# A change to a kernel

A Trainium2 kernel in raw Bass for eight cores. Each change is traced through the code before it is run; then its result is given, and at the end why.

## The inputs

From the reference program:

~~~python
D_MODEL = 1024
BATCH = 4
SEQ = 4096
DEPTH = 1
HEAD_DIM = 64
FOX_HEADS = 8
NSA_HEADS = 8
NSA_KV_GROUPS = 2
NSA_REP = NSA_HEADS // NSA_KV_GROUPS
CMP_BLOCK = 32
CMP_STRIDE = 16
CMP_HIDDEN = 256
SLC_BLOCK = 64
SLC_TOPK = 16
WINDOW = 512
Q_BLOCK = 128
REL_BUCKETS = 32
REL_MAX_DIST = 128
D_FF = 4 * D_MODEL
RMS_EPS = 1e-6
NEG_INF = -1e30
FORCED_SCORE = 1e4
SCALE = HEAD_DIM ** -0.5
FOX_W = FOX_HEADS * HEAD_DIM
NSA_W = NSA_HEADS * HEAD_DIM
KV_W = NSA_KV_GROUPS * HEAD_DIM
IN_SPLITS = (FOX_W, FOX_W, FOX_W, FOX_HEADS,
             NSA_W, KV_W, KV_W, KV_W, KV_W, KV_W, KV_W, 3 * NSA_HEADS,
             D_MODEL, D_MODEL)
IN_WIDTH = sum(IN_SPLITS)
def setup_inputs(seed: int = 0) -> dict:
    key = jax.random.key(seed)
    ks = jax.random.split(key, 20)
    def w(k, shape, fan_in):
        return jax.random.normal(k, shape, jnp.float32) * fan_in ** -0.5
    def gain(k, shape):
        return 1.0 + 0.05 * jax.random.normal(k, shape, jnp.float32)
    nrm = lambda k, shape: jax.random.normal(k, shape, jnp.float32)
    L = DEPTH
    return {
        "x": nrm(ks[0], (BATCH, SEQ, D_MODEL)),
        "rel_bias_table": 0.5 * nrm(ks[1], (REL_BUCKETS, NSA_HEADS)),
        "g_attn": gain(ks[2], (L, D_MODEL)),
        "w_in": w(ks[3], (L, D_MODEL, IN_WIDTH), D_MODEL),
        "b_forget": 3.0 + 0.5 * nrm(ks[4], (L, FOX_HEADS)),
        "cmp_pe_k": 0.5 * nrm(ks[5], (L, CMP_BLOCK, HEAD_DIM)),
        "cmp_w1_k": w(ks[6], (L, CMP_BLOCK * HEAD_DIM, CMP_HIDDEN), CMP_BLOCK * HEAD_DIM),
        "cmp_w2_k": w(ks[7], (L, CMP_HIDDEN, HEAD_DIM), CMP_HIDDEN),
        "cmp_pe_v": 0.5 * nrm(ks[8], (L, CMP_BLOCK, HEAD_DIM)),
        "cmp_w1_v": w(ks[9], (L, CMP_BLOCK * HEAD_DIM, CMP_HIDDEN), CMP_BLOCK * HEAD_DIM),
        "cmp_w2_v": w(ks[10], (L, CMP_HIDDEN, HEAD_DIM), CMP_HIDDEN),
        "w_br_fox": w(ks[11], (L, FOX_W, D_MODEL), FOX_W),
        "w_br_nsa": w(ks[12], (L, NSA_W, D_MODEL), NSA_W),
        "w_out": w(ks[13], (L, D_MODEL, D_MODEL), D_MODEL),
        "g_mlp": gain(ks[14], (L, D_MODEL)),
        "w_ff1": w(ks[15], (L, D_MODEL, D_FF), D_MODEL),
        "w_ff2": w(ks[16], (L, D_FF, D_MODEL), D_FF),
        "g_final": gain(ks[17], (D_MODEL,)),
    }
~~~

## The kernel

This version passes the check below. Parts that the changes do not touch are left out, as marked.

~~~python
import math
import contextlib
import numpy as np
import concourse.bass as bass
import concourse.mybir as mybir
from concourse.bass_utils import run_bass_kernel_spmd
F32 = mybir.dt.float32
BF16 = mybir.dt.bfloat16
ALU = mybir.AluOpType
AF = mybir.ActivationFunctionType
AX = mybir.AxisListType
SCALE = 0.125
EPS = 1e-6
BIG = 30000.0
class Sig:
    def __init__(self, nc, st, name, known, noted):
        self.sem = st.enter_context(nc.semaphore(name))
        self.n = 0
        self.known = known.get(name)
        self.noted = noted.setdefault(name, {})
    def up(self, key=None, by=1):
        self.n += by
        self.noted[key] = self.n
        return self.sem, by
    def at(self, key=None):
        return self.sem, 1 if self.known is None else self.known[key]
    def last(self):
        return self.sem, self.n
def _rel_bucket(dist):
    n = np.maximum(dist, 0)
    nf = np.maximum(n, 16).astype(np.float32)
    log_b = 16 + (np.log(nf / np.float32(16)) / np.float32(math.log(128 / 16)) * np.float32(16)).astype(np.int32)
    return np.where(n < 16, n, np.minimum(log_b, 31)).astype(np.int64)
def _onehot_dist(dist, valid):
    oh = np.zeros((32, dist.size), np.float32)
    b = _rel_bucket(dist)
    idx = np.nonzero(valid)[0]
    oh[b[idx], idx] = 1.0
    return oh
def _onehot_or_off(dist, valid):
    return np.concatenate([_onehot_dist(dist, valid), (~valid).astype(np.float32)[None, :]], axis=0)
def swap_tiles(a, par):
    if par == 0:
        return a
    v = a.reshape(*a.shape[:-1], -1, 2, 128)
    return v[..., ::-1, :].reshape(a.shape)
# ... lines 47 to 71 left out
        cur = qpos // 64
# ... lines 73 to 75 left out
        add = np.where(forced, 1e4, np.where(valid, 0.0, -1.0)).astype(np.float32)
# ... lines 77 to 82 left out
IN_SHAPES = dict(
# ... lines 84 to 92 left out
    def push(step):
        pend.append(step)
        while sum(s[0] == "pv" for s in pend) > 3:
            yield pend.pop(0)
            while pend and pend[0][0] == "fin":
                ended.add(pend[0])
                yield pend.pop(0)
    def flush():
        while pend:
            ended.add(pend[0])
            yield pend.pop(0)
# ... lines 104 to 137 left out
    def tail(g):
        while ("fin", g, "slc") not in ended:
            yield None
        yield None
        yield None
        yield ("o_tr", g)
        yield None
        yield None
        yield ("o_out", g)
        yield None
    def advance(gen, n):
        for _ in range(n):
            for step in gen:
                if step is None:
                    break
                yield step
    def drain(gen):
        for step in gen:
            if step is not None:
                yield step
    def branch(g, ph, tiles, filler, pace):
        for ti, j in enumerate(tiles):
            if ph == "fox":
                yield ("vp", g, j)
            yield ("qk", g, ph, j, ti)
            yield ("exp", g, ph, j)
            pace[1] += pace[0]
            yield from advance(filler, int(pace[1]))
            pace[1] -= int(pace[1])
            yield from push(("pv", g, ph, j, ti))
        yield from push(("fin", g, ph))
# ... lines 169 to 177 left out
        def next_steps(g=g):
            if g > 0:
                yield from tail(g - 1)
            if g < 15:
                yield from cmp_steps(g + 1)
# ... lines 183 to 197 left out
def units_of(g):
    return list(range(2 * g + 2)), [j for j in range(2 * g - 4, 2 * g + 2) if j >= 0], list(range(2 * g + 2))
FOX_COL = [(h % 2) * 512 + (h // 2) * 128 for h in range(8)]
NSA_COL = [h * 128 for h in range(8)]
def build(nc, known):
    noted = {}
    with contextlib.ExitStack() as st:
        _program(nc, st, known, noted)
    return noted
def _program(nc, st, known, noted):
    D = {k: nc.dram_tensor(k, list(v), F32, kind="ExternalInput").ap() for k, v in IN_SHAPES.items()}
    out = nc.dram_tensor("out", [2048, 1024], F32, kind="ExternalOutput").ap()
    ebs_w = nc.dram_tensor("ebs_w", [8 * 128, 1536], BF16, kind="Internal")
    ebs_s = nc.dram_tensor("ebs_s", [8 * 128, 768], BF16, kind="Internal")
    q_dram = nc.dram_tensor("q_own", [8, 128, 8, 256], BF16, kind="Internal").ap()
    h_dram = nc.dram_tensor("h_own", [8, 128, 8, 256], BF16, kind="Internal").ap()
    ARENA_BYTES = 212800
    arena = st.enter_context(nc.sbuf_tensor("arena", [128, ARENA_BYTES // 2], BF16))
    pairs = [st.enter_context(nc.psum_tensor(f"pair{i}", [128, 1024], F32)) for i in range(4)]
    class Alloc:
        def __init__(self, lo, hi):
            self.lo, self.hi, self.cur = lo, hi, lo
        def get(self, free_shape, dt):
            nel = int(np.prod(free_shape))
            nb = nel * (4 if dt == F32 else 2)
            nb = (nb + 63) // 64 * 64
            off = self.cur
            self.cur += nb
            assert self.cur <= self.hi, ("arena overflow", self.cur, self.hi)
            v = arena[:, off // 2:(off + nel * (4 if dt == F32 else 2)) // 2]
            if dt == F32:
                v = v.bitcast(F32)
            if len(free_shape) == 2:
                v = v.rearrange("p (a b) -> p a b", a=free_shape[0])
            elif len(free_shape) == 3:
                v = v.rearrange("p (a b c) -> p a b c", a=free_shape[0], b=free_shape[1])
            return v
    def bank(i, dt=F32):
        b = pairs[i // 2][:, (i % 2) * 512:(i % 2) * 512 + 512]
        return b if dt == F32 else b.bitcast(BF16)
    def sig(name):
        return Sig(nc, st, name, known, noted)
    A0 = Alloc(0, ARENA_BYTES)
    identb = A0.get([128], BF16)
# ... lines 242 to 245 left out
    EPS_AP = A0.get([1], F32)
    ONE_AP = A0.get([1], F32)
    misc_end = A0.cur
    KF = A0.get([4, 4096], BF16)
    VF = A0.get([32, 8, 65], BF16)
# ... lines 251 to 253 left out
    VS = A0.get([32, 2, 65], BF16)
    KW = A0.get([4096], BF16)
    VW = A0.get([32, 2, 65], BF16)
    NCt = A0.get([32, 8], F32)
    NCB = A0.get([17, 8], F32)
    KCc = A0.get([256], BF16)
    VCA = A0.get([2, 2, 64], BF16)
# ... lines 261 to 263 left out
    AT_ = Alloc(misc_end, misc_end + 32768)
# ... lines 265 to 273 left out
    AW = Alloc(R0, R0 + 32768)
    WKV = AW.get([8, 1800], BF16)
# ... lines 276 to 280 left out
    AA = Alloc(ebw_lo, ARENA_BYTES)
    WQ = AA.get([8, 1048], BF16)
# ... lines 283 to 285 left out
    FLOG = AA.get([32, 8], F32)
# ... lines 287 to 305 left out
    OT = Alloc(R0, ebw_lo).get([8, 2048], BF16)
    AE = Alloc(ebw_lo, ARENA_BYTES)
    EBW = AE.get([6, 8, 128], BF16)
    EBS = AE.get([3, 8, 128], BF16)
    QF = [AE.get([4, 128], BF16) for _ in range(2)]
    QA = [AE.get([8, 128], BF16) for _ in range(2)]
# ... lines 312 to 315 left out
    EV = AE.get([8, 65], F32)
# ... lines 317 to 333 left out
    PN = AE.get([128], BF16)
    vma = [AE.get([128], F32) for _ in range(2)]
    AF1 = Alloc(misc_end, R0)
    WG = AF1.get([8, 2048], BF16)
    WBF = AF1.get([4, 1024], BF16)
    WBN = AF1.get([4, 1024], BF16)
    AF1.cur = max(AF1.cur, kf_end)
    hT4 = [AF1.get([8, 512], BF16) for _ in range(2)]
# ... lines 342 to 345 left out
    f1_end = AF1.cur
    gfr = AF1.get([1024], F32)
    AFM = Alloc(ebw_lo, ARENA_BYTES)
    MT = AFM.get([8, 2048], BF16)
    WO = AFM.get([8, 1024], BF16)
    xt2 = [AFM.get([1024], F32) for _ in range(2)]
    AF2 = Alloc(misc_end, f1_end)
    ATt = AF2.get([32, 512], BF16)
    x1s = AF2.get([4, 1024], F32)
    FF1 = [AFM.get([8, 512], BF16)] + [AF2.get([8, 512], BF16) for _ in range(2)]
    h2T = AF2.get([8, 512], BF16)
    AF3 = Alloc(AF1.cur, ebw_lo)
    FF2 = [AF3.get([4, 1024], BF16) for _ in range(3)]
    xn2 = [AF3.get([1024], BF16) for _ in range(2)]
    ss2 = [AF3.get([1], F32) for _ in range(2)]
    rs2 = [AF3.get([1], F32) for _ in range(2)]
    sqr = [AF3.get([512], F32) for _ in range(2)]
    oto = [AF3.get([1024], F32) for _ in range(2)]
    CONV = {}
    conv_jobs = []
    for nm, (r_, c_) in (("wg", (1024, 2048)), ("wbf", (512, 1024)), ("wbn", (512, 1024)), ("wo", (1024, 1024)),
                         ("wf1", (1024, 4096)), ("wf2", (4096, 1024))):
        dst = nc.dram_tensor(nm + "_bf", [r_, c_], BF16, kind="Internal").ap()
# ... lines 369 to 380 left out
    xo_v = D["xo"].rearrange("(j p) n -> j p n", p=128)
    wg_v = CONV["wg"].rearrange("(c p) n -> p c n", p=128)
    wf1_v = CONV["wf1"].rearrange("(c p) n -> p c n", p=128)
    wf2_v = CONV["wf2"].rearrange("(c p) n -> p c n", p=128)
    gat_b = gat.rearrange("p (d o) -> p d o", o=1).broadcast_to([128, 8, 128])
    gml_b = gml.rearrange("p (d o) -> p d o", o=1).broadcast_to([128, 8, 128])
    ORDER = list(slot_order())
# ... lines 388 to 400 left out
    ld_wb, ld_wo, ld_gfr = sig("ld_wb"), sig("ld_wo"), sig("ld_gfr")
    ld_x2 = [sig(f"ld_x2{i}") for i in range(2)]
    ld_f1 = [sig(f"ld_f1{i}") for i in range(3)]
    ld_f2 = [sig(f"ld_f2{i}") for i in range(3)]
    st_out = [sig(f"st_out{i}") for i in range(2)]
    a_step, v_step = sig("a_step"), sig("v_step")
# ... lines 407 to 410 left out
    f_mm, g_wo, g_tr, g_f1, g_f2 = sig("f_mm"), sig("g_wo"), sig("g_tr"), sig("g_f1"), sig("g_f2")
# ... lines 412 to 414 left out
    f_ga, f_gb, g_rs, g_sq, h_sq, h_rs = sig("f_ga"), sig("f_gb"), sig("g_rs"), sig("g_sq"), sig("h_sq"), sig("h_rs")
# ... lines 416 to 420 left out
    f_t, g_x1, g_hT, g_at, h_x1, h_o = sig("f_t"), sig("g_x1"), sig("g_hT"), sig("g_at"), sig("h_x1"), sig("h_o")
    e_vpP, e_pmP, k_bf, e_onw, o_nb, f_mt, g_xn = (sig("e_vpP"), sig("e_pmP"), sig("k_bf"), sig("e_onw"), sig("o_nb"), sig("f_mt"),
                                                   sig("g_xn"))
    def fm_out(stl, n):
        return (a_fmA if n in (1, 3, 7, 9, 11, 13, 15, 16) else a_fmD).at((stl, n))
    def vp_done(g, j):
        return (e_vpD if j % 2 == 0 else e_vpP).at((g, j))
    def scores(u):
        return pairs[place[u] % 2]
    def branch_before(g, ph):
        return {"fox": (g - 1, "slc"), "win": (g, "fox"), "slc": (g, "win")}[ph]
    def sp(e):
# ... lines 433 to 493 left out
        for stl in range(2):
            for i in range(2):
                e.dma_start(out=hT4[stl][:, :, i * 256:i * 256 + 256], in_=h_dram[2 * stl + i]).then_inc(*ld_h[stl].up((stl, i), 16))
        e.wait_ge(*o_out.at(15))
        e.dma_start(out=WO[:, :, :], in_=CONV["wo"].rearrange("(c p) n -> p c n", p=128)).then_inc(*ld_wo.up("wo", 16))
        e.dma_start(out=gfr, in_=D["gfin"].partition_broadcast(128)[:, 0, :]).then_inc(*ld_gfr.up("gfr", 16))
        for j in range(2):
            e.dma_start(out=xt2[j], in_=xo_v[j]).then_inc(*ld_x2[j].up(j, 16))
        for d in range(8):
            e.dma_start(out=FF1[0][:, d, :], in_=wf1_v[:, d, 0:512]).then_inc(*ld_f1[0].up((0, d), 16))
        for stl in range(2, 4):
            e.wait_ge(*f_mm.at((stl - 2, 7, 1)))
            for i in range(2):
                e.dma_start(out=hT4[stl % 2][:, :, i * 256:i * 256 + 256], in_=h_dram[2 * stl + i]).then_inc(*ld_h[stl % 2].up((stl, i), 16))
        e.wait_ge(*f_mt.at((3, 7)))
        e.wait_ge(*f_mm.at((3, 7, 3)))
        for stl in range(4):
            for tt in range(4):
                j = stl * 4 + tt
                if j >= 2:
                    e.wait_ge(*g_x1.at((j - 2, 1)))
                    e.dma_start(out=xt2[j % 2], in_=xo_v[j]).then_inc(*ld_x2[j % 2].up(j, 16))
            for fc in range(8):
                n = stl * 8 + fc
                if n >= 3:
                    e.wait_ge(*g_f1.at((n - 3, 3)))
                if n > 0:
                    for d in range(8):
                        e.dma_start(out=FF1[n % 3][:, d, :], in_=wf1_v[:, d, fc * 512:(fc + 1) * 512]).then_inc(*ld_f1[n % 3].up((n, d), 16))
            for fc in range(8):
                n = stl * 8 + fc
                if n >= 3:
                    e.wait_ge(*g_f2.at(n - 3))
                for q4 in range(4):
                    e.dma_start(out=FF2[n % 3][:, q4, :], in_=wf2_v[:, fc * 4 + q4, :]).then_inc(*ld_f2[n % 3].up((n, q4), 16))
            for tt in range(4):
                j = stl * 4 + tt
                e.wait_ge(*h_o.at(j))
                e.dma_start(out=out[j * 128:(j + 1) * 128, :], in_=oto[j % 2]).then_inc(*st_out[j % 2].up(j, 16))
        e.wait_ge(*st_out[0].at(14))
        e.wait_ge(*st_out[1].at(15))
    def pool(e):
        e.dma_start(out=identb, in_=D["ident"][:, :]).then_inc(*ld_const.up("ident", 16))
        e.dma_start(out=mb[0], in_=D["mb0"][:, :]).then_inc(*ld_const.up("mb0", 16))
        e.dma_start(out=mb[1], in_=D["mb1"][:, :]).then_inc(*ld_const.up("mb1", 16))
# ... lines 539 to 546 left out
        for stl in range(8):
# ... lines 548 to 569 left out
        for s in ORDER:
# ... lines 571 to 601 left out
            elif kind == "fin" and s[2] == "win":
                e.wait_ge(*k_on.at((g, 1)))
                e.wait_ge(*e_fin.at((g, "win")))
                e.tensor_tensor(onw, onc[g % 2], onw, ALU.add).then_inc(*e_onw.up(g))
            elif kind == "fin" and s[2] == "slc":
                e.wait_ge(*e_fin.at((g, "slc")))
                e.wait_ge(*e_onw.at(g))
                if g > 0:
                    e.wait_ge(*o_tr.at(g - 1))
                e.tensor_tensor(onb, onw, ons, ALU.add).then_inc(*o_nb.up(g))
        for stl in range(4):
            for c in range(8):
                tsl = slice(stl * 512, (stl + 1) * 512)
                e.wait_ge(*f_t.at((stl, c, 1)))
                e.tensor_tensor(MT[:, c, tsl], t1, t2, ALU.add).then_inc(*f_mt.up((stl, c)))
        for j in range(16):
            e.wait_ge(*g_rs.at(j))
            e.tensor_scalar(xn2[j % 2], x1s[:, j % 4, :], rs2[j % 2], 1.0, ALU.mult, ALU.mult).then_inc(*g_xn.up(j))
    def act(e):
# ... lines 621 to 623 left out
        for n in range(3):
            e.wait_ge(*t_w.at(("w", n)))
            e.activation(roww[0:8, n * 512:(n + 1) * 512], bank(n + 1)[0:8, 0:512], AF.Exp).then_inc(*t_x.up(("w", n)))
        for n in range(2):
            w_ = 512 if n == 0 else 256
            e.wait_ge(*t_w.at(("s", n)))
            e.activation(rows_[0:8, n * 512:n * 512 + w_], bank(n + 4)[0:8, 0:w_], AF.Exp).then_inc(*t_x.up(("s", n)))
        for stl in range(8):
            for tt in range(4):
# ... lines 633 to 675 left out
        for s in ORDER:
# ... lines 677 to 691 left out
            elif kind == "c_exp":
# ... lines 693 to 698 left out
                for rr in range(2):
                    r = pr * 2 + rr
                    e.activation(sb[:, r, 0:ncol], bank(6 + pr)[:, rr * 256:rr * 256 + ncol], AF.Exp, scale=SCALE,
                                 accum_out=lsum[:, grp * 4 + r:grp * 4 + r + 1]).then_inc(*k_ex.up((g, grp, r)))
        for stl in range(4):
            for c in range(8):
                n = stl * 8 + c
                if n > 0:
                    e.wait_ge(*f_t.at(((n - 1) // 8, (n - 1) % 8, 1)))
                e.wait_ge(*f_mm.at((stl, c, 0)))
                e.activation(sga, bank(0)[:, 0:512], AF.Sigmoid).then_inc(*f_ga.up((stl, c)))
                e.wait_ge(*f_mm.at((stl, c, 1)))
                e.activation(sgb, bank(1)[:, 0:512], AF.Sigmoid).then_inc(*f_gb.up((stl, c)))
        for stl in range(4):
            for tt in range(4):
                j = stl * 4 + tt
                b = j % 2
                e.wait_ge(*g_x1.at((j, 1)))
                if j == 0:
                    e.wait_ge(*f_mt.at((3, 7)))
                if j >= 2:
                    e.wait_ge(*g_tr.at(j - 2))
                e.activation(xn2[b], x1s[:, tt, :], AF.Square, accum_out=ss2[b]).then_inc(*a_step.up(("g", j)))
                e.wait_ge(*a_step.at(("g", j)))
                if j >= 2:
                    e.wait_ge(*g_xn.at(j - 2))
                e.activation(rs2[b], ss2[b], AF.Ln, bias=EPS_AP, scale=1.0 / 1024).then_inc(*a_step.up(("g1", j)))
                e.wait_ge(*a_step.at(("g1", j)))
                e.activation(rs2[b], rs2[b], AF.Exp, scale=-0.5).then_inc(*g_rs.up(j))
            for ffc in range(32):
                n = stl * 32 + ffc
                e.wait_ge(*g_f1.at((n // 4, n % 4)))
                if n >= 2:
                    e.wait_ge(*g_at.at(n - 2))
                e.activation(sqr[n % 2], bank(2 + ffc % 4)[:, 0:512], AF.Square).then_inc(*g_sq.up(n))
            for tt in range(4):
                j = stl * 4 + tt
                b = j % 2
                e.wait_ge(*h_x1.at((j, 1)))
                if j >= 2:
                    e.wait_ge(*st_out[b].at(j - 2))
                e.activation(oto[b], x1s[:, tt, :], AF.Square, accum_out=ss2[b]).then_inc(*h_sq.up(j))
                e.wait_ge(*h_sq.at(j))
                e.activation(rs2[b], ss2[b], AF.Ln, bias=EPS_AP, scale=1.0 / 1024).then_inc(*a_step.up(("h1", j)))
                e.wait_ge(*a_step.at(("h1", j)))
                e.activation(rs2[b], rs2[b], AF.Exp, scale=-0.5).then_inc(*h_rs.up(j))
    def norm_act(e, j):
        b = j % 2
        e.wait_ge(*ld_x[b].at(j))
        if j >= 2:
            e.wait_ge(*a_tr.at(j - 2))
        e.activation(xns[b], xts[b], AF.Square, accum_out=sss[b]).then_inc(*a_step.up(("a0", j)))
        e.wait_ge(*a_step.at(("a0", j)))
        e.activation(rstds[b], sss[b], AF.Ln, bias=EPS_AP, scale=1.0 / 1024).then_inc(*a_step.up(("a1", j)))
        e.wait_ge(*a_step.at(("a1", j)))
        e.activation(rstds[b], rstds[b], AF.Exp, scale=-0.5).then_inc(*a_step.up(("a2", j)))
        e.wait_ge(*a_step.at(("a2", j)))
        e.activation(xns[b], xts[b], AF.Copy, scale=rstds[b]).then_inc(*a_xn.up(j))
    def mm(e, o, lhsT, rhs, first, last):
        return e.matmul(o, lhsT, rhs, start=first, stop=last, skip_group_check=True)
    def pe(e):
        def tr_a(j):
            b = j % 2
            e.wait_ge(*a_xn.at(j))
            if j > 1:
                e.wait_ge(*a_hT.at(j - 2))
            for d in range(8):
                i_ = e.transpose(bank(6 + b, BF16)[:, d * 128:(d + 1) * 128], xns[b][:, d * 128:(d + 1) * 128], identb)
            i_.then_inc(*a_tr.up(j))
# ... lines 768 to 783 left out
        for stl in range(8):
# ... lines 785 to 869 left out
        for s in ORDER:
            kind, g = s[0], s[1]
            if kind == "qk":
# ... lines 873 to 875 left out
                S = scores(u)
# ... lines 877 to 903 left out
            elif kind == "pv":
# ... lines 905 to 915 left out
                for h in range(8):
                    if ti == 0 and h % 4 == 0 and (g, ph) != (0, "fox"):
                        e.wait_ge(*e_ev.at((*branch_before(g, ph), h // 4)))
                    V = VPs[j % 4][:, h, :] if ph == "fox" else (VW if ph == "win" else VS)[:, j, h // 4, :]
# ... lines 920 to 964 left out
            elif kind == "c_pn":
                e.wait_ge(*k_top.at((g, 1)))
                e.transpose(bank(6, BF16)[:, 0:128], PN, identb).then_inc(*k_pn.up(g))
            elif kind == "o_tr":
                e.wait_ge(*o_nb.at(g))
# ... lines 970 to 977 left out
        e.wait_ge(*ld_wg[0].at("b"))
        e.wait_ge(*ld_wb.at("n"))
        for stl in range(4):
# ... lines 981 to 983 left out
            for c in range(8):
# ... lines 985 to 996 left out
                i_.then_inc(*f_mm.up((stl, c, 1)))
                e.wait_ge(*(f_t.at((*prev, 0)) if n else o_out.at(15)))
                for d in range(4):
                    i_ = mm(e, bank(2)[:, 0:512], WBF[:, d, c * 128:(c + 1) * 128], OT[:, d, tsl], d == 0, d == 3)
                i_.then_inc(*f_mm.up((stl, c, 2)))
                if n > 0:
                    e.wait_ge(*f_t.at((*prev, 1)))
                for d in range(4):
                    i_ = mm(e, bank(3)[:, 0:512], WBN[:, d, c * 128:(c + 1) * 128], OT[:, 4 + d, tsl], d == 0, d == 3)
                i_.then_inc(*f_mm.up((stl, c, 3)))
        e.wait_ge(*ld_wo.at("wo"))
        e.wait_ge(*f_t.at((3, 7, 1)))
        e.wait_ge(*f_mt.at((3, 7)))
        for stl in range(4):
            for tt in range(4):
                t0 = stl * 512 + tt * 128
                j = stl * 4 + tt
                if j >= 4:
                    e.wait_ge(*h_x1.at((j - 4, 1)))
                for half in range(2):
                    for d in range(8):
                        i_ = mm(e, bank(tt * 2 + half)[:, 0:512], MT[:, d, t0:t0 + 128], WO[:, d, half * 512:(half + 1) * 512], d == 0, d == 7)
                    i_.then_inc(*g_wo.up((j, half)))
            for tt in range(4):
                j = stl * 4 + tt
                e.wait_ge(*g_xn.at(j))
                e.wait_ge(*(g_hT.at(j - 2) if tt >= 2 else g_x1.at((stl * 4, 1))))
                for d in range(8):
                    i_ = e.transpose(bank(tt % 2, BF16)[:, d * 128:(d + 1) * 128], xn2[j % 2][:, d * 128:(d + 1) * 128], identb)
                i_.then_inc(*g_tr.up(j))
            e.wait_ge(*g_hT.at(stl * 4 + 3))
            for fc in range(8):
                n = stl * 8 + fc
                e.wait_ge(*ld_f1[n % 3].at((n, 7)))
                for q4 in range(4):
                    ffc = fc * 4 + q4
                    e.wait_ge(*(g_at.at(stl * 32 + ffc - 4) if ffc >= 4 else g_x1.at((stl * 4 + 2, 1))))
                    for d in range(8):
                        i_ = mm(e, bank(2 + ffc % 4)[:, 0:512], FF1[n % 3][:, d, q4 * 128:(q4 + 1) * 128], h2T[:, d, :], d == 0, d == 7)
                    i_.then_inc(*g_f1.up((n, q4)))
            e.wait_ge(*g_at.at(stl * 32 + 31))
            for fc in range(8):
                n = stl * 8 + fc
                e.wait_ge(*ld_f2[n % 3].at((n, 3)))
                for tt in range(4):
                    for q4 in range(4):
# ... lines 1043 to 1046 left out
                i_.then_inc(*g_f2.up(n))
    def dve(v):
# ... lines 1049 to 1060 left out
        v.tensor_scalar(BAx.rearrange("p h k -> p k h"), bank(0)[:, 0:200].rearrange("p (k h) -> p k h", k=25), 8.0, None,
                        ALU.mult).then_inc(*t_bao.up())
        v.wait_ge(*t_bao.at())
        for part in range(3):
# ... lines 1065 to 1069 left out
        def norm_dve(j):
            stl, tt = j // 4, j % 4
            v.wait_ge(*a_tr.at(j))
            if stl >= 2 and tt == 0:
                v.wait_ge(*a_fm.at((stl - 2, 16)))
                v.wait_ge(*st_h[stl % 2].at(stl - 2))
            pv = bank(6 + j % 2, BF16).rearrange("p (d t) -> p d t", d=8)
            v.tensor_tensor(hTs[stl % 2][:, :, tt * 128:(tt + 1) * 128], pv, gat_b, ALU.mult).then_inc(*a_hT.up(j))
# ... lines 1078 to 1080 left out
        for stl in range(8):
# ... lines 1082 to 1138 left out
        for s in ORDER:
# ... lines 1140 to 1246 left out
            elif kind == "c_on":
# ... lines 1248 to 1253 left out
                v.tensor_tensor(onc[g % 2][:, cs, :], bank(7)[:, 0:256].rearrange("p (h d) -> p h d", h=4),
                                coefc[:, cs].rearrange("p (h o) -> p h o", o=1).broadcast_to([128, 4, 64]), ALU.mult).then_inc(*k_on.up((g, grp)))
            elif kind == "c_pno":
                v.wait_ge(*k_pn.at(g))
# ... lines 1258 to 1264 left out
        for stl in range(4):
            for c in range(8):
                n = stl * 8 + c
                if n > 0:
                    v.wait_ge(*f_mt.at(((n - 1) // 8, (n - 1) % 8)))
                v.wait_ge(*f_ga.at((stl, c)))
                v.wait_ge(*f_mm.at((stl, c, 2)))
                v.tensor_tensor(t1, bank(2)[:, 0:512], sga, ALU.mult).then_inc(*f_t.up((stl, c, 0)))
                v.wait_ge(*f_gb.at((stl, c)))
                v.wait_ge(*f_mm.at((stl, c, 3)))
                v.tensor_tensor(t2, bank(3)[:, 0:512], sgb, ALU.mult).then_inc(*f_t.up((stl, c, 1)))
        v.wait_ge(*f_mt.at((3, 7)))
        v.wait_ge(*ld_gfr.at("gfr"))
        for stl in range(4):
            for tt in range(4):
                j = stl * 4 + tt
                v.wait_ge(*ld_x2[j % 2].at(j))
                if j >= 4:
                    v.wait_ge(*h_o.at(j - 4))
                for half in range(2):
                    hs = slice(half * 512, (half + 1) * 512)
                    v.wait_ge(*g_wo.at((j, half)))
                    v.tensor_tensor(x1s[:, tt, hs], bank(tt * 2 + half)[:, 0:512], xt2[j % 2][:, hs], ALU.add).then_inc(*g_x1.up((j, half)))
            for tt in range(4):
                j = stl * 4 + tt
                v.wait_ge(*g_tr.at(j))
                if stl > 0 and tt == 0:
                    v.wait_ge(*g_f1.at((stl * 8 - 1, 3)))
                v.tensor_tensor(h2T[:, :, tt * 128:(tt + 1) * 128], bank(tt % 2, BF16).rearrange("p (d t) -> p d t", d=8), gml_b,
                                ALU.mult).then_inc(*g_hT.up(j))
            for ffc in range(32):
                n = stl * 32 + ffc
                if ffc == 0 and stl > 0:
                    v.wait_ge(*g_f2.at(stl * 8 - 1))
                v.wait_ge(*g_sq.at(n))
                v.scalar_tensor_tensor(ATt[:, ffc, :], bank(2 + ffc % 4)[:, 0:512], 0.0, sqr[n % 2], ALU.is_gt, ALU.mult).then_inc(*g_at.up(n))
            v.wait_ge(*g_f2.at(stl * 8 + 7))
            for tt in range(4):
                j = stl * 4 + tt
                for half in range(2):
                    hs = slice(half * 512, (half + 1) * 512)
                    v.tensor_tensor(x1s[:, tt, hs], bank(tt * 2 + half)[:, 0:512], x1s[:, tt, hs], ALU.add).then_inc(*h_x1.up((j, half)))
                v.wait_ge(*h_rs.at(j))
                v.scalar_tensor_tensor(oto[j % 2], x1s[:, tt, :], rs2[j % 2], gfr, ALU.mult, ALU.mult).then_inc(*h_o.up(j))
    def forget_sums(v):
        v.wait_ge(*d_sum.at())
        tot = bank(1)[:, 0:256].rearrange("p (u w h) -> p u w h", u=16, w=2)
        cum = bank(0)[:, 0:256].rearrange("p (u w h) -> p u w h", u=16, w=2)
        nc4 = NCt.rearrange("p (u w) h -> p u w h", w=2)
        v.memset(NCB[:, 0, :], 0.0)
        v.tensor_copy(duo, tot[:, :, 0, :]).then_inc(*v_step.up("duo"))
        v.wait_ge(*v_step.at("duo"))
        v.scalar_tensor_tensor(nc4[:, :, 1, :], duo, c01[:, 0:1], cum[:, :, 1, :], ALU.mult, ALU.add)
        v.tensor_tensor(duo, duo, tot[:, :, 1, :], ALU.add).then_inc(*v_step.up("duo2"))
        v.tensor_copy(nc4[:, :, 0, :], tot[:, :, 1, :]).then_inc(*v_step.up("n0"))
        v.wait_ge(*v_step.at("n0"))
        v.scalar_tensor_tensor(nc4[:, :, 0, :], nc4[:, :, 0, :], c01[:, 1:2], cum[:, :, 0, :], ALU.mult, ALU.add).then_inc(*v_step.up("n1"))
        v.wait_ge(*v_step.at("n1"))
        for u in range(16):
            v.tensor_tensor(NCB[:, u + 1, :], NCB[:, u, :], duo[:, u, :], ALU.add).then_inc(*v_step.up(("off", u)))
            v.wait_ge(*v_step.at(("off", u)))
        for w in range(2):
            i_ = v.tensor_tensor(nc4[:, :, w, :], nc4[:, :, w, :], NCB[:, 0:16, :], ALU.add)
        i_.then_inc(*v_step.up("nc"))
# ... lines 1329 to 1361 left out
    for core in range(8):
# ... lines 1363 to 1367 left out
    for core in range(8):
# ... lines 1369 to 1371 left out
~~~

## The check

Each version is built for the chip and then run in the instruction-level simulator with its race detector on. The run must end, and the outputs must be finite and agree with the reference within bounds. A version can fail by a data race, a semaphore race, a deadlock, NaN or inf, wrong values, a read of memory that it has not written, or a refusal by the build. The simulator fills memory that was never written with NaN and refuses most reads of bytes that still belong to an earlier tile.

## Change 1, to the kernel above

~~~diff
--- before.py
+++ after.py
@@ -337,7 +337,9 @@
     WG = AF1.get([8, 2048], BF16)
     WBF = AF1.get([4, 1024], BF16)
     WBN = AF1.get([4, 1024], BF16)
+    x1_0 = AF1.get([4, 1024], F32)
     AF1.cur = max(AF1.cur, kf_end)
+    hT4_lo = AF1.cur
     hT4 = [AF1.get([8, 512], BF16) for _ in range(2)]
     sga = AF1.get([512], F32)
     sgb = AF1.get([512], F32)
@@ -345,22 +347,27 @@
     t2 = AF1.get([512], F32)
     f1_end = AF1.cur
     gfr = AF1.get([1024], F32)
+    h2_0 = AF1.get([8, 512], BF16)
+    xn2 = [AF1.get([1024], BF16) for _ in range(2)]
+    ss2 = [AF1.get([1], F32) for _ in range(2)]
+    rs2 = [AF1.get([1], F32) for _ in range(2)]
     AFM = Alloc(ebw_lo, ARENA_BYTES)
     MT = AFM.get([8, 2048], BF16)
     WO = AFM.get([8, 1024], BF16)
     xt2 = [AFM.get([1024], F32) for _ in range(2)]
-    AF2 = Alloc(misc_end, f1_end)
+    AF2 = Alloc(misc_end, misc_end + 49152)
     ATt = AF2.get([32, 512], BF16)
-    x1s = AF2.get([4, 1024], F32)
     FF1 = [AFM.get([8, 512], BF16)] + [AF2.get([8, 512], BF16) for _ in range(2)]
-    h2T = AF2.get([8, 512], BF16)
+    AF4 = Alloc(hT4_lo, f1_end)
+    x1s = [x1_0, AF4.get([4, 1024], F32)]
+    h2T = [h2_0, AF4.get([8, 512], BF16)]
     AF3 = Alloc(AF1.cur, ebw_lo)
     FF2 = [AF3.get([4, 1024], BF16) for _ in range(3)]
-    xn2 = [AF3.get([1024], BF16) for _ in range(2)]
-    ss2 = [AF3.get([1], F32) for _ in range(2)]
-    rs2 = [AF3.get([1], F32) for _ in range(2)]
+    ss3 = [AF3.get([1], F32) for _ in range(2)]
+    rs3 = [AF3.get([1], F32) for _ in range(2)]
     sqr = [AF3.get([512], F32) for _ in range(2)]
     oto = [AF3.get([1024], F32) for _ in range(2)]
+    ENDS = (1, 2, 3, 0)
     CONV = {}
     conv_jobs = []
     for nm, (r_, c_) in (("wg", (1024, 2048)), ("wbf", (512, 1024)), ("wbn", (512, 1024)), ("wo", (1024, 1024)),
@@ -501,36 +508,51 @@
             e.dma_start(out=xt2[j], in_=xo_v[j]).then_inc(*ld_x2[j].up(j, 16))
         for d in range(8):
             e.dma_start(out=FF1[0][:, d, :], in_=wf1_v[:, d, 0:512]).then_inc(*ld_f1[0].up((0, d), 16))
+        def load_x(j):
+            e.wait_ge(*g_x1.at((j - 2, 1)))
+            e.dma_start(out=xt2[j % 2], in_=xo_v[j]).then_inc(*ld_x2[j % 2].up(j, 16))
+        def load_f1(n):
+            for d in range(8):
+                e.dma_start(out=FF1[n % 3][:, d, :], in_=wf1_v[:, d, (n % 8) * 512:(n % 8 + 1) * 512]).then_inc(*ld_f1[n % 3].up((n, d), 16))
+        def load_f2(n):
+            if n >= 3:
+                e.wait_ge(*g_f2.at(n - 3))
+            for q4 in range(4):
+                e.dma_start(out=FF2[n % 3][:, q4, :], in_=wf2_v[:, (n % 8) * 4 + q4, :]).then_inc(*ld_f2[n % 3].up((n, q4), 16))
+        def store(j):
+            e.wait_ge(*h_o.at(j))
+            e.dma_start(out=out[j * 128:(j + 1) * 128, :], in_=oto[j % 2]).then_inc(*st_out[j % 2].up(j, 16))
         for stl in range(2, 4):
             e.wait_ge(*f_mm.at((stl - 2, 7, 1)))
             for i in range(2):
                 e.dma_start(out=hT4[stl % 2][:, :, i * 256:i * 256 + 256], in_=h_dram[2 * stl + i]).then_inc(*ld_h[stl % 2].up((stl, i), 16))
-        e.wait_ge(*f_mt.at((3, 7)))
+            load_x(2 * stl - 2)
+            load_x(2 * stl - 1)
+        load_x(4)
+        load_x(5)
         e.wait_ge(*f_mm.at((3, 7, 3)))
+        for n in range(1, 3):
+            load_f1(n)
         for stl in range(4):
-            for tt in range(4):
-                j = stl * 4 + tt
-                if j >= 2:
-                    e.wait_ge(*g_x1.at((j - 2, 1)))
-                    e.dma_start(out=xt2[j % 2], in_=xo_v[j]).then_inc(*ld_x2[j % 2].up(j, 16))
+            for fc in range(2, 8):
+                n = stl * 8 + fc
+                if fc > 2:
+                    e.wait_ge(*g_f1.at((n - 3, 3)))
+                    load_f1(n)
+                if fc == 3 and stl > 0:
+                    for tt in ENDS:
+                        store((stl - 1) * 4 + tt)
+                if 4 <= fc < 8 and stl < 3 and stl * 4 + fc + 2 < 16:
+                    load_x(stl * 4 + fc + 2)
             for fc in range(8):
                 n = stl * 8 + fc
-                if n >= 3:
-                    e.wait_ge(*g_f1.at((n - 3, 3)))
-                if n > 0:
-                    for d in range(8):
-                        e.dma_start(out=FF1[n % 3][:, d, :], in_=wf1_v[:, d, fc * 512:(fc + 1) * 512]).then_inc(*ld_f1[n % 3].up((n, d), 16))
-            for fc in range(8):
-                n = stl * 8 + fc
-                if n >= 3:
-                    e.wait_ge(*g_f2.at(n - 3))
-                for q4 in range(4):
-                    e.dma_start(out=FF2[n % 3][:, q4, :], in_=wf2_v[:, fc * 4 + q4, :]).then_inc(*ld_f2[n % 3].up((n, q4), 16))
-            for tt in range(4):
-                j = stl * 4 + tt
-                e.wait_ge(*h_o.at(j))
-                e.dma_start(out=out[j * 128:(j + 1) * 128, :], in_=oto[j % 2]).then_inc(*st_out[j % 2].up(j, 16))
-        e.wait_ge(*st_out[0].at(14))
+                load_f2(n)
+                if fc < 3 and stl < 3:
+                    e.wait_ge(*g_f1.at((n + 5, 3)))
+                    load_f1(n + 8)
+        for tt in ENDS:
+            store(12 + tt)
+        e.wait_ge(*st_out[0].at(12))
         e.wait_ge(*st_out[1].at(15))
     def pool(e):
         e.dma_start(out=identb, in_=D["ident"][:, :]).then_inc(*ld_const.up("ident", 16))
@@ -609,14 +631,18 @@
                 if g > 0:
                     e.wait_ge(*o_tr.at(g - 1))
                 e.tensor_tensor(onb, onw, ons, ALU.add).then_inc(*o_nb.up(g))
+        def scaled(j):
+            e.wait_ge(*g_rs.at(j))
+            e.tensor_scalar(xn2[j % 2], x1s[j // 4 % 2][:, j % 4, :], rs2[j % 2], 1.0, ALU.mult, ALU.mult).then_inc(*g_xn.up(j))
         for stl in range(4):
             for c in range(8):
                 tsl = slice(stl * 512, (stl + 1) * 512)
                 e.wait_ge(*f_t.at((stl, c, 1)))
                 e.tensor_tensor(MT[:, c, tsl], t1, t2, ALU.add).then_inc(*f_mt.up((stl, c)))
-        for j in range(16):
-            e.wait_ge(*g_rs.at(j))
-            e.tensor_scalar(xn2[j % 2], x1s[:, j % 4, :], rs2[j % 2], 1.0, ALU.mult, ALU.mult).then_inc(*g_xn.up(j))
+                if stl == 1 and c % 2 == 1:
+                    scaled(c // 2)
+        for j in range(4, 16):
+            scaled(j)
     def act(e):
         e.wait_ge(*v_init.at("eps"))
         norm_act(e, 0)
@@ -709,39 +735,48 @@
                 e.activation(sga, bank(0)[:, 0:512], AF.Sigmoid).then_inc(*f_ga.up((stl, c)))
                 e.wait_ge(*f_mm.at((stl, c, 1)))
                 e.activation(sgb, bank(1)[:, 0:512], AF.Sigmoid).then_inc(*f_gb.up((stl, c)))
+                if stl == 1 and c % 2 == 1:
+                    norm_mlp(e, c // 2)
         for stl in range(4):
-            for tt in range(4):
-                j = stl * 4 + tt
-                b = j % 2
-                e.wait_ge(*g_x1.at((j, 1)))
-                if j == 0:
-                    e.wait_ge(*f_mt.at((3, 7)))
-                if j >= 2:
-                    e.wait_ge(*g_tr.at(j - 2))
-                e.activation(xn2[b], x1s[:, tt, :], AF.Square, accum_out=ss2[b]).then_inc(*a_step.up(("g", j)))
-                e.wait_ge(*a_step.at(("g", j)))
-                if j >= 2:
-                    e.wait_ge(*g_xn.at(j - 2))
-                e.activation(rs2[b], ss2[b], AF.Ln, bias=EPS_AP, scale=1.0 / 1024).then_inc(*a_step.up(("g1", j)))
-                e.wait_ge(*a_step.at(("g1", j)))
-                e.activation(rs2[b], rs2[b], AF.Exp, scale=-0.5).then_inc(*g_rs.up(j))
             for ffc in range(32):
                 n = stl * 32 + ffc
                 e.wait_ge(*g_f1.at((n // 4, n % 4)))
                 if n >= 2:
                     e.wait_ge(*g_at.at(n - 2))
                 e.activation(sqr[n % 2], bank(2 + ffc % 4)[:, 0:512], AF.Square).then_inc(*g_sq.up(n))
-            for tt in range(4):
-                j = stl * 4 + tt
-                b = j % 2
-                e.wait_ge(*h_x1.at((j, 1)))
-                if j >= 2:
-                    e.wait_ge(*st_out[b].at(j - 2))
-                e.activation(oto[b], x1s[:, tt, :], AF.Square, accum_out=ss2[b]).then_inc(*h_sq.up(j))
-                e.wait_ge(*h_sq.at(j))
-                e.activation(rs2[b], ss2[b], AF.Ln, bias=EPS_AP, scale=1.0 / 1024).then_inc(*a_step.up(("h1", j)))
-                e.wait_ge(*a_step.at(("h1", j)))
-                e.activation(rs2[b], rs2[b], AF.Exp, scale=-0.5).then_inc(*h_rs.up(j))
+                if ffc < 4 and stl > 0:
+                    norm_out(e, (stl - 1) * 4 + ENDS[ffc])
+                if stl < 3 and ffc % 4 == 0 and 4 <= ffc < 20:
+                    norm_mlp(e, (stl + 1) * 4 + ffc // 4 - 1)
+        for tt in ENDS:
+            norm_out(e, 12 + tt)
+    def norm_mlp(e, j):
+        b = j % 2
+        e.wait_ge(*g_x1.at((j, 1)))
+        if j >= 2:
+            e.wait_ge(*g_tr.at(j - 2))
+        e.activation(xn2[b], x1s[j // 4 % 2][:, j % 4, :], AF.Square, accum_out=ss2[b]).then_inc(*a_step.up(("g", j)))
+        e.wait_ge(*a_step.at(("g", j)))
+        if j >= 2:
+            e.wait_ge(*g_xn.at(j - 2))
+        e.activation(rs2[b], ss2[b], AF.Ln, bias=EPS_AP, scale=1.0 / 1024).then_inc(*a_step.up(("g1", j)))
+        e.wait_ge(*a_step.at(("g1", j)))
+        e.activation(rs2[b], rs2[b], AF.Exp, scale=-0.5).then_inc(*g_rs.up(j))
+    def norm_out(e, j):
+        b = j % 2
+        e.wait_ge(*h_x1.at((j, 1)))
+        if j >= 4:
+            e.wait_ge(*st_out[b].at(out_before(j)))
+        elif j in (3, 0):
+            e.wait_ge(*st_out[b].at(out_before(j)))
+        e.activation(oto[b], x1s[j // 4 % 2][:, j % 4, :], AF.Square, accum_out=ss3[b]).then_inc(*h_sq.up(j))
+        e.wait_ge(*h_sq.at(j))
+        e.activation(rs3[b], ss3[b], AF.Ln, bias=EPS_AP, scale=1.0 / 1024).then_inc(*a_step.up(("h1", j)))
+        e.wait_ge(*a_step.at(("h1", j)))
+        e.activation(rs3[b], rs3[b], AF.Exp, scale=-0.5).then_inc(*h_rs.up(j))
+    def out_before(j):
+        stl, tt = j // 4, j % 4
+        return {1: stl * 4 - 1, 2: stl * 4 - 4, 3: stl * 4 + 1, 0: stl * 4 + 2}[tt]
     def norm_act(e, j):
         b = j % 2
         e.wait_ge(*ld_x[b].at(j))
@@ -975,6 +1010,16 @@
                 for c in range(4):
                     i_ = e.transpose(bank(6, BF16)[:, 512 + c * 128:512 + (c + 1) * 128], onb2[:, c * 128:(c + 1) * 128], identb)
                 i_.then_inc(*o_tr.up(g))
+        def project(j, b):
+            for half in range(2):
+                for d in range(8):
+                    i_ = mm(e, bank(b + half)[:, 0:512], MT[:, d, j * 128:(j + 1) * 128], WO[:, d, half * 512:(half + 1) * 512], d == 0, d == 7)
+                i_.then_inc(*g_wo.up((j, half)))
+        def tr_g(j, b):
+            e.wait_ge(*g_xn.at(j))
+            for d in range(8):
+                i_ = e.transpose(bank(b, BF16)[:, d * 128:(d + 1) * 128], xn2[j % 2][:, d * 128:(d + 1) * 128], identb)
+            i_.then_inc(*g_tr.up(j))
         e.wait_ge(*ld_wg[0].at("b"))
         e.wait_ge(*ld_wb.at("n"))
         for stl in range(4):
@@ -1004,47 +1049,68 @@
                 for d in range(4):
                     i_ = mm(e, bank(3)[:, 0:512], WBN[:, d, c * 128:(c + 1) * 128], OT[:, 4 + d, tsl], d == 0, d == 3)
                 i_.then_inc(*f_mm.up((stl, c, 3)))
-        e.wait_ge(*ld_wo.at("wo"))
-        e.wait_ge(*f_t.at((3, 7, 1)))
+                if stl == 1 and c % 2 == 0:
+                    if c == 0:
+                        e.wait_ge(*ld_wo.at("wo"))
+                        e.wait_ge(*f_mt.at((0, 7)))
+                    else:
+                        e.wait_ge(*g_x1.at((c // 2 - 1, 1)))
+                    project(c // 2, 4)
+                    if c > 0:
+                        tr_g(c // 2 - 1, 6 + (c // 2 - 1) % 2)
+                elif (stl, c) == (2, 0):
+                    tr_g(3, 7)
         e.wait_ge(*f_mt.at((3, 7)))
         for stl in range(4):
-            for tt in range(4):
-                t0 = stl * 512 + tt * 128
-                j = stl * 4 + tt
-                if j >= 4:
-                    e.wait_ge(*h_x1.at((j - 4, 1)))
-                for half in range(2):
-                    for d in range(8):
-                        i_ = mm(e, bank(tt * 2 + half)[:, 0:512], MT[:, d, t0:t0 + 128], WO[:, d, half * 512:(half + 1) * 512], d == 0, d == 7)
-                    i_.then_inc(*g_wo.up((j, half)))
-            for tt in range(4):
-                j = stl * 4 + tt
-                e.wait_ge(*g_xn.at(j))
-                e.wait_ge(*(g_hT.at(j - 2) if tt >= 2 else g_x1.at((stl * 4, 1))))
-                for d in range(8):
-                    i_ = e.transpose(bank(tt % 2, BF16)[:, d * 128:(d + 1) * 128], xn2[j % 2][:, d * 128:(d + 1) * 128], identb)
-                i_.then_inc(*g_tr.up(j))
             e.wait_ge(*g_hT.at(stl * 4 + 3))
             for fc in range(8):
                 n = stl * 8 + fc
                 e.wait_ge(*ld_f1[n % 3].at((n, 7)))
                 for q4 in range(4):
                     ffc = fc * 4 + q4
-                    e.wait_ge(*(g_at.at(stl * 32 + ffc - 4) if ffc >= 4 else g_x1.at((stl * 4 + 2, 1))))
+                    if ffc >= 4:
+                        e.wait_ge(*g_at.at(stl * 32 + ffc - 4))
+                    elif stl > 0:
+                        e.wait_ge(*h_x1.at((stl * 4 - 3 + ffc // 2, ffc % 2)))
+                    elif ffc < 2:
+                        e.wait_ge(*f_t.at((3, 7, ffc)))
                     for d in range(8):
-                        i_ = mm(e, bank(2 + ffc % 4)[:, 0:512], FF1[n % 3][:, d, q4 * 128:(q4 + 1) * 128], h2T[:, d, :], d == 0, d == 7)
+                        i_ = mm(e, bank(2 + ffc % 4)[:, 0:512], FF1[n % 3][:, d, q4 * 128:(q4 + 1) * 128], h2T[stl % 2][:, d, :], d == 0, d == 7)
                     i_.then_inc(*g_f1.up((n, q4)))
-            e.wait_ge(*g_at.at(stl * 32 + 31))
+                j = (stl + 1) * 4 + fc
+                if stl < 3 and fc < 4:
+                    if fc > 0:
+                        e.wait_ge(*g_x1.at((j - 1, 1)))
+                    elif stl > 0:
+                        e.wait_ge(*h_x1.at((stl * 4 - 1, 1)))
+                    project(j, 6)
+                if stl < 3 and 1 <= fc < 5:
+                    if fc > 2:
+                        e.wait_ge(*g_hT.at(j - 3))
+                    elif stl > 0:
+                        e.wait_ge(*h_x1.at((stl * 4 - 4, 1)))
+                    tr_g(j - 1, (fc - 1) % 2)
+            if stl < 3:
+                e.wait_ge(*g_hT.at(stl * 4 + 7))
+            elif stl == 3:
+                e.wait_ge(*h_x1.at((8, 1)))
+                e.wait_ge(*h_x1.at((11, 1)))
             for fc in range(8):
                 n = stl * 8 + fc
                 e.wait_ge(*ld_f2[n % 3].at((n, 3)))
-                for tt in range(4):
+                e.wait_ge(*g_at.at(stl * 32 + fc * 4 + 3))
+                for tt in ((0, 3, 1, 2) if fc < 7 else ENDS):
+                    if fc == 0 and tt in (1, 2):
+                        e.wait_ge(*g_at.at(stl * 32 + 27 + 2 * tt))
                     for q4 in range(4):
                         ffc = fc * 4 + q4
                         for half in range(2):
                             i_ = mm(e, bank(tt * 2 + half)[:, 0:512], ATt[:, ffc, tt * 128:(tt + 1) * 128],
                                     FF2[n % 3][:, q4, half * 512:(half + 1) * 512], ffc == 0, ffc == 31)
-                i_.then_inc(*g_f2.up(n))
+                    if fc == 7:
+                        i_.then_inc(*g_f2.up(n if tt == 0 else ("tile", stl, tt)))
+                if fc < 7:
+                    i_.then_inc(*g_f2.up(n))
     def dve(v):
         v.memset(EPS_AP, EPS)
         v.memset(ONE_AP, 1.0).then_inc(*v_init.up("eps"))
@@ -1262,6 +1328,25 @@
             elif kind == "o_out":
                 v.wait_ge(*o_tr.at(g))
                 v.tensor_copy(OT[:, :, g * 128:(g + 1) * 128], bank(6, BF16)[:, 0:1024].rearrange("p (c t) -> p c t", c=8)).then_inc(*o_out.up(g))
+        def add_x(j, b):
+            v.wait_ge(*ld_x2[j % 2].at(j))
+            for half in range(2):
+                hs = slice(half * 512, (half + 1) * 512)
+                v.wait_ge(*g_wo.at((j, half)))
+                v.tensor_tensor(x1s[j // 4 % 2][:, j % 4, hs], bank(b + half)[:, 0:512], xt2[j % 2][:, hs], ALU.add).then_inc(*g_x1.up((j, half)))
+        def turned(j, b):
+            v.wait_ge(*g_tr.at(j))
+            v.tensor_tensor(h2T[j // 4 % 2][:, :, j % 4 * 128:(j % 4 + 1) * 128], bank(b, BF16).rearrange("p (d t) -> p d t", d=8), gml_b,
+                            ALU.mult).then_inc(*g_hT.up(j))
+        def add_mlp(j):
+            x1 = x1s[j // 4 % 2][:, j % 4, :]
+            v.wait_ge(*g_f2.at(j // 4 * 8 + 7 if j % 4 == 0 else ("tile", j // 4, j % 4)))
+            for half in range(2):
+                hs = slice(half * 512, (half + 1) * 512)
+                v.tensor_tensor(x1[:, hs], bank(j % 4 * 2 + half)[:, 0:512], x1[:, hs], ALU.add).then_inc(*h_x1.up((j, half)))
+        def finished(j):
+            v.wait_ge(*h_rs.at(j))
+            v.scalar_tensor_tensor(oto[j % 2], x1s[j // 4 % 2][:, j % 4, :], rs3[j % 2], gfr, ALU.mult, ALU.mult).then_inc(*h_o.up(j))
         for stl in range(4):
             for c in range(8):
                 n = stl * 8 + c
@@ -1273,39 +1358,30 @@
                 v.wait_ge(*f_gb.at((stl, c)))
                 v.wait_ge(*f_mm.at((stl, c, 3)))
                 v.tensor_tensor(t2, bank(3)[:, 0:512], sgb, ALU.mult).then_inc(*f_t.up((stl, c, 1)))
+                if stl == 1 and c % 2 == 0:
+                    add_x(c // 2, 4)
+                if stl == 1 and c % 2 == 1 and c > 1:
+                    turned(c // 2 - 1, 6 + (c // 2 - 1) % 2)
+                if (stl, c) == (2, 1):
+                    turned(3, 7)
         v.wait_ge(*f_mt.at((3, 7)))
         v.wait_ge(*ld_gfr.at("gfr"))
         for stl in range(4):
-            for tt in range(4):
-                j = stl * 4 + tt
-                v.wait_ge(*ld_x2[j % 2].at(j))
-                if j >= 4:
-                    v.wait_ge(*h_o.at(j - 4))
-                for half in range(2):
-                    hs = slice(half * 512, (half + 1) * 512)
-                    v.wait_ge(*g_wo.at((j, half)))
-                    v.tensor_tensor(x1s[:, tt, hs], bank(tt * 2 + half)[:, 0:512], xt2[j % 2][:, hs], ALU.add).then_inc(*g_x1.up((j, half)))
-            for tt in range(4):
-                j = stl * 4 + tt
-                v.wait_ge(*g_tr.at(j))
-                if stl > 0 and tt == 0:
-                    v.wait_ge(*g_f1.at((stl * 8 - 1, 3)))
-                v.tensor_tensor(h2T[:, :, tt * 128:(tt + 1) * 128], bank(tt % 2, BF16).rearrange("p (d t) -> p d t", d=8), gml_b,
-                                ALU.mult).then_inc(*g_hT.up(j))
             for ffc in range(32):
                 n = stl * 32 + ffc
-                if ffc == 0 and stl > 0:
-                    v.wait_ge(*g_f2.at(stl * 8 - 1))
                 v.wait_ge(*g_sq.at(n))
                 v.scalar_tensor_tensor(ATt[:, ffc, :], bank(2 + ffc % 4)[:, 0:512], 0.0, sqr[n % 2], ALU.is_gt, ALU.mult).then_inc(*g_at.up(n))
-            v.wait_ge(*g_f2.at(stl * 8 + 7))
-            for tt in range(4):
-                j = stl * 4 + tt
-                for half in range(2):
-                    hs = slice(half * 512, (half + 1) * 512)
-                    v.tensor_tensor(x1s[:, tt, hs], bank(tt * 2 + half)[:, 0:512], x1s[:, tt, hs], ALU.add).then_inc(*h_x1.up((j, half)))
-                v.wait_ge(*h_rs.at(j))
-                v.scalar_tensor_tensor(oto[j % 2], x1s[:, tt, :], rs2[j % 2], gfr, ALU.mult, ALU.mult).then_inc(*h_o.up(j))
+                if ffc < 4 and stl > 0:
+                    finished((stl - 1) * 4 + ENDS[ffc])
+                fc = ffc // 4
+                if stl < 3 and ffc % 4 == 3 and fc < 4:
+                    add_x((stl + 1) * 4 + fc, 6)
+                if stl < 3 and ffc % 4 == 0 and 2 <= fc < 6:
+                    turned((stl + 1) * 4 + fc - 2, fc % 2)
+            for tt in ENDS:
+                add_mlp(stl * 4 + tt)
+        for tt in ENDS:
+            finished(12 + tt)
     def forget_sums(v):
         v.wait_ge(*d_sum.at())
         tot = bank(1)[:, 0:256].rearrange("p (u w h) -> p u w h", u=16, w=2)
~~~

### Trace

1. Hunks in order.
- Allocation: `x1_0` after `WBN`; `h2_0`, `xn2`, `ss2`, `rs2` after `gfr`; `AF2` shrinks to 49152 bytes; `AF4` lies over `hT4`..`t2`; `x1s` and `h2T` become pairs; `ss3`, `rs3` are new; `ENDS = (1, 2, 3, 0)`.
- `sp`: helpers `load_x`, `load_f1`, `load_f2`, `store`; new order on `ld_x2`, `ld_f1`, `ld_f2`, `st_out`.
- `pool`: `scaled(0..3)` moves into fusion stl 1.
- `act`: `norm_mlp`, `norm_out`, `out_before`.
- `pe`: `project` in stl 1 and `tr_g` in stl 1 and at (2, 0) (banks 4 to 7), and both in the MLP (banks 6, 7, 0, 1); second product in tile order 0, 3, 1, 2, at fc = 7 in the order of `ENDS`; `g_f2` gains tile keys.
- `dve`: `add_x`, `turned`, `add_mlp`, `finished`.

2. Overlays. WG 32768 + WBF 8192 + WBN 8192 = 49152, and `AF2` holds ATt 32768 plus two FF1 of 8192 = 49152: an exact fit. FF1[1] and FF1[2] are loaded after `f_mm.at((3, 7, 3))`, so WBF and WBN are finished with. `AF4` spans hT4 16384 plus four F32 [512] buffers at 2048 = 24576 if the partly omitted lines hold `sga`..`t2` as printed; x1s[1] 16384 + h2T[1] 8192 fills it. Whether `AF1` stays under R0 and `AF3` under `ebw_lo` depends on omitted lines; no total can be formed.

3. Does x1s[1] overwrite hT4 while it is read? Its first write is `add_x(4, 6)` after `g_wo((4, 0))`, issued by PE after every `f_mm`. The Trainium skill (tensor engine page) states that matmuls complete in program order, so hT4 is finished. h2T[1] is first written by `turned(4, 0)`, after `v.wait_ge(*f_mt.at((3, 7)))`, so the pool has finished with t1 and t2. Both are safe.

4. `sp`, traced by hand. Before the loop, xt2[0] gets x tile 0 and xt2[1] tile 1: ld_x2[0] = 16, ld_x2[1] = 16. `for stl in range(2, 4)` then runs `load_x(2 * stl - 2)` and `load_x(2 * stl - 1)`.
- stl = 2: tiles 2 and 3, waiting on g_x1((0, 1)) and ((1, 1)); both counters go to 32.
- stl = 3: tiles 4 and 5, waiting on g_x1((2, 1)) and ((3, 1)); both counters go to 48.
- After the loop stand `load_x(4)` and `load_x(5)`. Tiles 4 and 5 are therefore issued a second time; the counters go to 64.

5. Question: is the second load of tile 4 ordered after the first? Its only guard is `e.wait_ge(*g_x1.at((j - 2, 1)))` = g_x1((2, 1)), the same count the first load already passed. Between the two, SP issues load_x(5), which waits on g_x1((3, 1)); that says nothing about the completion of the first load of tile 4. No wait on ld_x2 exists in `sp`. Both copies write all of xt2[0], 128 x 4096 bytes. The DMA page of the Trainium skill says descriptors of one queue start in order, but a later one may finish its write before an earlier one, and only the completion semaphore orders two DMAs. So two writes to xt2[0] have nothing ordering them, and likewise xt2[1] with tile 5. The bytes are equal, so the values would be right, but the accesses are unordered.

6. Does this also upset the counts? `noted[4]` is overwritten with 64, so `add_x(4, 6)` waits for 64, which needs both copies. Tile 6 follows g_x1((4, 1)), hence after both; its count is 80. The semaphore is sound and the DVE read cannot overlap a copy. The fault is write against write only.

7. PSUM in stl 1. `project(0, 4)` uses banks 4 and 5 at c = 0; each later project waits g_x1 of the preceding tile. `tr_g(2, 6)` at c = 6 needs turned(0) finished: the wait g_x1((2, 1)) precedes it, and DVE issues turned(0) at c = 3 before add_x(2) at c = 4. The Trainium skill says a next Vector op starts only after the pipe empties, with exceptions for unheld ones, but DVE is a strict FIFO; the writer of g_x1 stands several ops later. No conflict appears.

8. Deadlock in stl 1? PE at c = 2 waits g_xn(0), from pool after f_mt((1, 1)), from DVE c = 1, from PE c = 1. Act norm_mlp(0) comes after sga and sgb of c = 1. norm_mlp(2) at c = 5 waits g_tr(0), PE c = 2. SP's load_x(3) waits g_x1((1, 1)) at c = 2, ahead of the hT4[1] load that stl 3 needs; it is met in stl 1. No cycle.

9. MLP banks, middle trip stl = 1. ffc 0..3 wait h_x1((1, 0)), (1, 1), (2, 0), (2, 1): banks 2 to 5. project(8, 6) waits h_x1((3, 1)); tr_g(8, 0) waits h_x1((0, 1)). In the second product, banks 0, 1, 6, 7 follow `g_hT.at(11)`, and banks 2, 3 follow g_at(32 + 29), whose ffc values 28 and 29 used those banks; tile 2 waits for 31. At stl = 3 the waits are h_x1((8, 1)) and ((11, 1)). Each bank has its release.

10. Reuse of x1s[0]: finished(0) at ffc 3 of stl 1 stands before add_x(8, 6) in the same trip, and norm_out(0) is behind h_rs(0). ATt rewriting in stl 1 follows add_mlp's waits on all four tiles.

11. Output buffers. Order 1, 2, 3, 0, 5, 6, 7, 4: `out_before` gives 3→1, 0→2, 5→3, 6→0, 7→5, 4→6, each the preceding user of the same parity. The final waits, 12 and 15, are the last stores of their parities. Could SP stall? store(1) follows load_f1(11), needing g_f1((8, 3)); PE reaches ffc 3 without any store. It proceeds.

12. Weight loads: load_f1(n + 8) waits g_f1((n + 5, 3)), the last user of that slot; load_f2 waits g_f2(n - 3). load_x(6) at fc = 4 waits g_x1((4, 1)) and feeds add_x at ffc 11, before which only g_f1((1, 3)) is needed. Closed.

13. Weighing. The other printed chains close. The doubled `load_x(4)` and `load_x(5)` put two unordered DMA writes on the same SBUF bytes on every schedule, and a race detector should report the pair. The values would agree, and the remaining doubt is whether the detector treats one queue as ordered. The forecast is a data race on xt2, met late in the fusion phase.

Verdict before the run: it fails with a data race (chance of passing: 14 in 100).

### Result

The version failed with a data race.

~~~text
RaceCondition: Single-core race (core 0)
WRITE(arena) without proper synchronization with prior op WRITE(arena) that updates ld_x20 to 48, but this WRITE only waited on ld_x20 >= 32. Both are SDMA packets (numbered per (queue, engine) ring, over the whole run, in the order their producers registered them): prior is packets on HWDGE queue of SP (qSPDynamicHW) engines 0,1,2,3,4,5,6,7,8,9,10,11,12,13,14,15 (#148 on engine 0); current is packets on HWDGE queue of SP (qSPDynamicHW) engines 0,1,2,3,4,5,6,7,8,9,10,11,12,13,14,15 (#150 on engine 0): same ring (engine 0), but no packet from #148 up to (not including) #150 carries DMB or WB, a [cut]
Prior Instruction I-25843 :  SP DMACopy out=[dt.float32@arena_set+48912:[[53200, 128], [1, 1024]]] in=[dt.float32@xo_set+524288:[[1024, 128], [1, 1024]]] queue=qSPDynamicHW mode=Copy oob_is_err=True cce_op=AluOpType.bypass single_packet=False ant_dge_precooked=True  update:S[ld_x20]+=16
Current Instruction I-25847 :  SP DMACopy out=[dt.float32@arena_set+48912:[[53200, 128], [1, 1024]]] in=[dt.float32@xo_set+524288:[[1024, 128], [1, 1024]]] queue=qSPDynamicHW mode=Copy oob_is_err=True cce_op=AluOpType.bypass single_packet=False ant_dge_precooked=True  update:S[ld_x20]+=16
~~~

## Trying a fix

Step 5 found this fault. Both instructions copy xo offset 524288 = 4 * 128 * 1024, tile 4: I-25843 raises ld_x20 to 48, I-25847 is covered only to 32. The message is cut. Both trailing calls must go, since the loop's last trip already loads tiles 4 and 5.

~~~diff
--- before.py
+++ after.py
@@ -529,6 +529,4 @@
             load_x(2 * stl - 2)
             load_x(2 * stl - 1)
-        load_x(4)
-        load_x(5)
         e.wait_ge(*f_mm.at((3, 7, 3)))
         for n in range(1, 3):
~~~

Each x tile is now loaded once, and each load waits for the add that read its buffer before. Counts at tiles 4 and 5 become 48, at 6 and 7 they become 64, and Sig records them again on both sides. The first load in the MLP phase stays `load_x(6)`. The risk is a later fault that the race hid, most likely in overlays resting on left-out lines; the printed bank, buffer and store chains close, so passing is likely. Chance of passing: 86 in 100.

The patched version failed with a data race.

~~~text
RaceCondition: Single-core race (core 0)
WRITE(arena) without proper synchronization with prior op READ(arena) which is DVE instruction #1487, but this WRITE is only synchronized with DVE instructions through #1483.
Prior Instruction I-20664 : DVE TensorScalarPtr out=[dt.float32@arena_set+34320:[[53200, 128], [1, 1024]]] in=[dt.float32@arena_set+12560:[[53200, 128], [1, 1024]], dt.float32@arena_set+33264:[[53200, 128], [1, 1]], dt.float32@arena_set+22928:[[53200, 128], [1, 1024]]] op0=AluOpType.mult reverse0=False op1=AluOpType.mult reverse1=False apply_transpose=False is_tensor_scalar_addr=False is_scalar_tensor_tensor=True is_tensor_tensor_scan=False negate_second_output=False  update:S[h_o]++1
[cut]
~~~

### A second try, on top of the first

The pair on ld_x20 is gone; a second fault that it hid now shows. I-20664 has the form of `finished`: it raises h_o and reads column 12560, a first tile. The write is cut off, but the code points to `add_x(8, 6)`: in stl 1, ffc 0 to 3 issue one `g_at` operation each, followed by `finished(1)`, (2), (3), (0). If (0) is #1487, (2) is #1483. That is as far as `v.wait_ge(*h_rs.at(j))` reaches, through `st_out` of tile 2. Next, `add_x(8, 6)` overwrites tile 0 of `x1s[0]`. The change removed `v.wait_ge(*h_o.at(j - 4))`, which ordered this write after that read. With two buffers the earlier user is j - 8, so `add_x` must wait for its h_o; tiles 8 to 15 all need it.

~~~diff
--- before.py
+++ after.py
@@ -1329,4 +1329,6 @@
         def add_x(j, b):
             v.wait_ge(*ld_x2[j % 2].at(j))
+            if j >= 8:
+                v.wait_ge(*h_o.at(j - 8))
             for half in range(2):
                 hs = slice(half * 512, (half + 1) * 512)
~~~

The wait puts each reuse of an x1s tile after the final product that read it. It cannot deadlock: `finished` for all four tiles of the earlier block is issued by ffc 3, ahead of `add_x`, and needs nothing from it. Counts of h_o follow 1, 2, 3, 0, and the last of them covers the rest. The reuses of `ATt`, `h2T` and `oto` on one engine pass through another engine's signal. The cut message leaves the writer inferred, and a later race may still be hidden. Chance of passing: 86 in 100.

The patched version passed the check.

The run confirms that both faults are gone; it was not run on a chip. The patch cures them and gives up nothing of the change. "tiles 8 to 15 all need it" is false: only 8 and 12 directly follow `finished(0)` and (4); for the others a later `g_sq` wait already covers the read. "Both trailing calls must go" is too strong: dropping the stl = 3 calls would also do. The first try's "the printed bank, buffer and store chains close" is false too: the reuse of tile 0 of `x1s[0]` did not close.

## Why change 1 failed

Two DMA writes to the same bytes need the first one proved complete before the second is issued. The DMA page of the Trainium skill states that ring order starts descriptors in order but does not finish their writes in order. The original kernel issued each tile once, and each reload stood behind g_x1 of tile j - 2, whose add had waited for the earlier load.

The second fault is a write after a read on one engine. Program order on DVE was not accepted between `finished(0)` and `add_x(8, 6)`: the write needs a wait that reaches the read. The original supplied it with h_o of tile j - 4. That the wait on h_o alone was added for the passing run bears out the inferred writer.

On a chip the code points to no harm from the double load: both copies carry the same bytes, key 4 notes 64, so `add_x(4, 6)` waits for both, and tile 6 comes later. Not run.

The trace in hindsight. Steps 4 and 5 decided the first fault: the duplicated tiles, then the lone guard g_x1((2, 1)). Step 6 rightly found the counts 64 and 80 sound.

Step 10 saw the second pair and rested on program order, although the removed `v.wait_ge(*h_o.at(j - 4))` stood in the diff; the second run did not accept that order. So "The other printed chains close" in step 13 is false.

Step 13 is also false in "met late in the fusion phase": the gates are f_mm((1, 7, 1)) and g_x1((3, 1)), both in the second of four stl trips, so about halfway. The first result settles its doubt: the detector does not take one ring as order between two writes. Step 2's fit under R0 and `ebw_lo` rested on left-out lines; this build reached the simulator, so no allocation was refused.

To carry over. When a load loop is moved and split into a helper called from several places, list the tile indices each call issues; a tile issued twice, with nothing between that waits for the first load to complete, gives two unordered DMA writes even when the bytes are equal. When buffers are doubled, move the old reuse wait to the new distance, here from j - 4 to j - 8, and do not drop it because reader and writer share an engine; between two compute instructions it may go only where another wait or an explicit drain already reaches the read.
